# A change to a kernel

A Trainium2 kernel in raw Bass. Each change is traced through the code before it is run; then its result is given, and at the end why.

## The inputs

From the reference program:

~~~python
D_MODEL = 1024
BATCH = 1
SEQ = 512
DEPTH = 2
N_MIXERS = 2
EPS = 1e-6
ATTN_HEADS = 16
ATTN_KV_HEADS = 4
ATTN_HEAD_DIM = D_MODEL // ATTN_HEADS
ATTN_GROUP = ATTN_HEADS // ATTN_KV_HEADS
WINDOW = 128
BLOCK = 128
ROPE_THETA = 500000.0
ROPE_DIM = ATTN_HEAD_DIM // 4
Q_W = ATTN_HEADS * ATTN_HEAD_DIM
KV_W = ATTN_KV_HEADS * ATTN_HEAD_DIM
MEM_LEN = 256
MEM_HEADS = 4
MEM_HEAD_DIM = 128
MEM_W = MEM_HEADS * MEM_HEAD_DIM
LRU_WIDTH = D_MODEL
LRU_BLOCKS = 8
LRU_BLOCK_DIM = LRU_WIDTH // LRU_BLOCKS
LRU_C = 8.0
CONV_WIDTH = 4
CONV_LEFT = (CONV_WIDTH - 1) // 2
ATTN_IN_W = Q_W + 2 * KV_W + MEM_W
LRU_IN_W = 2 * LRU_WIDTH + MEM_W
MIX_OUT_W = Q_W + MEM_W
D_FF = 4 * D_MODEL
NEG = -1e30
GRID_W = 64
WIN_H_MAX = 8
WIN_W = 16
COL_BLOCK = 16
COL_SLAB = 32
NA_HEADS = 8
NA_HEAD_DIM = 64
NA_WIDTH = NA_HEADS * NA_HEAD_DIM
GLA_HEADS = 4
GLA_DK = 64
GLA_DV = 128
GLA_QK_WIDTH = GLA_HEADS * GLA_DK
GLA_V_WIDTH = GLA_HEADS * GLA_DV
GLA_GATE_RANK = 16
GLA_TAU = 16.0
def setup_inputs(seed=0):
    out = dict(first_inputs(seed))
    for name, value in second_inputs(seed + 1).items():
        if name != "x":
            out[name + "_2"] = value
    return out
def setup_inputs(seed=0):
    import zlib
    import numpy as np
    out = dict(_drawn_inputs(seed))
    spreads = {}
    factors = {'mem_norm': 7.019,
     'attn_sinks': 8.0,
     'lru_ba': 36.867,
     'lru_bx': 8.0,
     'ffn1_norm_2': 4.528,
     'na_rpb_2': 3.245,
     'na_gain_2': 16.299,
     'gla_gain_2': 27.004,
     'ffn2_norm_2': 6.389,
     'b_gate_f_2': 2.939,
     'b_gate_b_2': 2.746}
    for name, (base, spread) in spreads.items():
        noise = np.random.default_rng([zlib.crc32(name.encode()), seed]).standard_normal(out[name].shape)
        drawn = base * np.exp(spread * noise) if base else spread * noise
        out[name] = __import__('jax').numpy.asarray(drawn.astype(out[name].dtype))
    for name, factor in factors.items():
        out[name] = (out[name] * factor).astype(out[name].dtype)
    return out
~~~

## The kernel

This version passes the check below. Parts that the changes do not touch are left out, as marked.

~~~python
import itertools
import math
import numpy as np
import concourse.bass as bass
from concourse import mybir
F32 = mybir.dt.float32
F32R = mybir.dt.float32r
I32 = mybir.dt.int32
U8 = mybir.dt.uint8
ALU = mybir.AluOpType
ACT = mybir.ActivationFunctionType
AX_X = mybir.AxisListType.X
P = 128
D = 1024
DT = D // P
S = 512
SB = S // P
# ... lines 18 to 30 left out
GLA_HEADS, GLA_DK, GLA_DV = 4, 64, 128
# ... lines 32 to 37 left out
for _name, _w in (("mem_norm", DT), ("norm", 12 * DT), ("conv_w", DT * CONV), ("conv_b", DT), ("ba", 2 * DT),
                  ("bx", 2 * DT), ("lam", 2 * DT), ("b_gate", DEPTH * 4), ("gla_gain", DEPTH), ("na_gain", DEPTH * 4),
# ... lines 40 to 56 left out
        self.last = last
def plan():
    ph = []
    norm = 0
    for l in range(DEPTH):
        if l == 0:
            ph.append(Phase("in1_0", "proj", 8, 16, 2, norm=norm, layer=0))
# ... lines 64 to 77 left out
    for l in range(DEPTH):
        for f in range(2):
# ... lines 80 to 84 left out
            if f == 0:
                ph.append(Phase(f"in2_{l}", "proj", 12, 16, 2, norm=norm, layer=2 + l))
# ... lines 87 to 89 left out
    at = dict(slab=0, hid=0, swi=0)
    for p in ph:
        p.at = dict(at)
# ... lines 93 to 112 left out
MEM_SPLITS = {1: 2, 4: 3, 9: 4, 10: 5, 12: 6, 13: 7, 16: 8, 17: 9}
OUT_FILL = {17: (0, 0, 4), 18: (0, 4, 8), 19: (1, 0, 4)}
STEPS = [256, 128] + LEVELS
NSTEP = len(STEPS)
# ... lines 117 to 123 stand in the diff
    if H == 128:
        return [((2 * d + m) * P, (2 * m + d) * P, (2 * m + 1 - d) * P, P) for d in range(2) for m in range(2)]
    return [(m * 256, (m + 2 * d) * P, (2 - 2 * d) * P, 256) for m in range(2)]
def program(nc, a, out):
    def sem(name):
        return nc.alloc_semaphore(name)
    base = 16512
    KB = 1024
    def at(name, shape, dt, off):
        return nc.alloc_sbuf_tensor_at(name, [P] + shape, dt, offset=base + off)
    o_x, o_xg, o_raw, o_spl, o_mem, o_big, o_const = (0, 16 * KB, 48 * KB, 64 * KB, 96 * KB, 112 * KB, 192 * KB)
# ... lines 135 to 151 left out
    proj = at("proj", [24, S], F32, o_big)
# ... lines 153 to 160 left out
    mixG_hi = at("mixG_hi", [4, S], F32R, o_big + 64 * KB)
    mixG_lo = at("mixG_lo", [4, S], F32R, o_big + 72 * KB)
# ... lines 163 to 168 left out
    vtok_w = at("vtok_w", [SB, WIN_KV * WIN_D], F32, o_big + 20 * KB)
# ... lines 170 to 187 left out
    gsum = at("gsum", [2, 2, S], F32, o_big + 16 * KB)
    att = at("att", [GLA_HEADS, SB * SB, P], F32, o_xg)
    fac = at("fac", [2, 2, 2, S], F32, o_big)
    dec = at("dec", [2, 2, 2, S], F32, o_big + 64 * KB)
# ... lines 192 to 198 stand in the diff
    l_e = at("l_e", [2, 2, S], F32, o_big + 70 * KB)
    c = [o_const]
    def const(name, shape, dt=F32):
        size = int(np.prod(shape)) * mybir.dt.size(dt)
        t = at(name, shape, dt, c[0])
        c[0] += (size + 31) // 32 * 32
        return t
    ident = const("ident", [P])
    ones = const("ones", [P])
    vec = const("vec", [NVEC])
    r_bc = const("r_bc", [S])
    l_y = at("l_y", [2, S], F32, c[0])
    ssq = const("ssq", [S])
    sq = const("sq", [S])
    l_w = at("l_w", [2, S], F32, c[0])
    tmp = const("tmp", [2, S])
    win_mask = const("win_mask", [3 * P])
    na_mask = const("na_mask", [3, SLAB_C])
    wgate = const("wgate", [256])
    mx = const("mx", [4])
    nmx = const("nmx", [2, 4])
    smx = const("smx", [2, 4])
    esink = const("esink", [2, 4])
    rowsum = const("rowsum", [2, 4])
    den = const("den", [4])
    rec = const("rec", [4])
    nss = const("nss", [1])
    nvar = const("nvar", [1])
    npow = const("npow", [1])
    neg_half = const("neg_half", [1])
    eps_c = const("eps_c", [1])
    eps2_c = const("eps2_c", [1])
# ... lines 231 to 236 stand in the diff
    mem_rms = sq[:, 0:MEM]
    mid_sq, mid_ss = tmp[:, 0, :], tmp[:, 1, :]
    ps = nc.alloc_psum_tensor("ps", [P, 8, BANK], F32)
# ... lines 240 to 249 left out
    evac = sem("evac")
# ... lines 251 to 323 left out
    a_read = sem("a_read")
    go_psum = sem("go_psum")
    gsq_done = sem("gsq_done")
# ... lines 327 to 332 stand in the diff
    lam_e = sem("lam_e")
    wg_in = [sem(f"wg_in{n}") for n in range(5)]
    cv0 = sem("cv0")
# ... lines 336 to 369 left out
    g_step = sem("g_step")
    gy_ready = sem("gy_ready")
# ... lines 372 to 378 left out
    def window_units():
        us = []
        for pair, half, b in itertools.product(range(2), range(2), range(SB)):
            u = Unit()
            kbs = [k for k in (b - 1, b, b + 1) if 0 <= k < SB]
# ... lines 384 to 386 left out
            u.q = [proj[g * WIN_D:(g + 1) * WIN_D, pair * 4 + i, b * P:(b + 1) * P] for g, i in heads]
            u.k = [proj[g * WIN_D:(g + 1) * WIN_D, 8 + pair, k0:k0 + u.nk * P] for g, i in heads]
            u.mask = win_mask[:, (kbs[0] - b + 1) * P:(kbs[0] - b + 1 + u.nk) * P]\
                .unsqueeze(1).to_broadcast([P, 2, u.nk * P])
            u.scale = WIN_D ** -0.5
# ... lines 392 to 400 left out
    def memory_units(l):
# ... lines 402 to 404 left out
        for b, h0 in itertools.product(range(SB), range(0, MEM_HEADS, nh)):
            u = Unit()
            u.nk, u.d, u.kind, u.layer, u.nh = MEM // P, MEM_D, "memory", l, nh
            u.q = [proj[:, q0 + h0 + i, b * P:(b + 1) * P] for i in range(nh)]
            u.k = [mk[l][:, h0 + i, :] for i in range(nh)]
            u.mask, u.scale = None, MEM_D ** -0.5
# ... lines 411 to 418 left out
    def near_units(l):
        us = []
        for j in range(NCB):
            c0 = j * CB + NA_OFF[j]
            for half in range(2):
# ... lines 424 to 426 left out
                for h in (half * 4 + i for i in NEAR_ORDER):
                    lo = NA_D * (h % 2)
                    u.q.append(proj[lo:lo + NA_D, h // 2, j * P:(j + 1) * P])
                    u.k.append(proj[lo:lo + NA_D, 4 + h // 2, :].rearrange("p (r c) -> p r c", c=COLS)
                               [:, :, c0:c0 + SLAB_C])
                u.mask = bias_n[:, j % 2, half * 4:half * 4 + 4, :]
                u.scale = NA_D ** -0.5
# ... lines 434 to 497 left out
    def _(sp):
# ... lines 499 to 506 left out
        sp.dma_start(ident[:], a["ident"]).then_inc(const_in, 16)
        sp.dma_start(na_mask[:], a["na_mask"]).then_inc(const_in, 16)
        for p in PHASES:
            w = p.tiles * P
            if p.name == "in1_1":
                sp.wait_ge(o_psum, SECTIONS["window"][-1].n + 1)
                sp.dma_start(wg_lru[:], a["gates"][:, 0:4].rearrange("p n w -> p n w")).then_inc(wg_in[0], 16)
                for j in range(p.slabs):
# ... lines 515 to 517 left out
                    if 5 <= j < 9:
                        sp.wait_ge(g_mm, j - 4)
                        sp.dma_start(wg_lru[:, j - 5, :], a["gates"][:, j - 1]).then_inc(wg_in[j - 4], 16)
# ... lines 521 to 531 left out
    def _(pool):
# ... lines 533 to 544 left out
        def squares(n, wait, own=DT):
# ... lines 546 to 625 left out
        def exponents(l):
            pool.wait_ge(gs_done, l + 1)
            pool.wait_ge(o_psum, SECTIONS[f"near{l}"][-1].n + 1)
            for s, H in enumerate(STEPS):
# ... lines 630 to 632 left out
                for part in range(2):
                    for f in range(2):
                        to = dec[:, s % 2, part, f, :].rearrange("p (n u h) -> p n u h", u=2, h=H)
                        for u in range(2):
                            d = 1 - (part + u) % 2
                            sums = gsum[:, d, f, :]
# ... lines 639 to 644 left out
        for p in PHASES:
            if p.name == "out1_1":
                n = gained(MIX_NEXT)
                squares(n, lambda m: pool.wait_ge(evac, 3 * m + half_out(0, 0)), 4)
                for b in range(4):
                    pool.wait_ge(half_sq, b + 1)
                    pool.wait_ge(ssq_ready, 4 + b + DT * n)
                    pool.tensor_tensor(ssq[:], ssq[:], tmp[:, b % 2, :], ALU.add).then_inc(ssq_ready, 1)
# ... lines 653 to 666 left out
    def _(pe):
        def token_rms(n):
# ... lines 669 to 671 left out
            if n == 0:
                pe.matmul(ps[:, 7, :], ones[:], x_sq[:, 0, :], start=True, stop=True).then_inc(ss_mm, 1)
            elif n == gained(MID + 1):
                pe.wait_ge(mid_ss_ready, DT)
                pe.matmul(ps[:, 6, :], ones[:], mid_ss, start=True, stop=True).then_inc(mid_mm, 1)
                pe.matmul(ps[:, 7, :], ones[:], ssq[:], start=True, stop=False)
                pe.matmul(ps[:, 7, :], eps_ones[:], mid_ss, start=False, stop=True).then_inc(ss_mm, 1)
            else:
                pe.matmul(ps[:, 7, :], ones[:], ssq[:], start=True, stop=True).then_inc(ss_mm, 1)
        def memory_sums():
            pe.wait_ge(mem_sq_done, 1)
            pe.matmul(ps[:, 6, 0:MEM], ones[:], mem_sq[:, 0, :], start=True, stop=True).then_inc(mem_ss, 1)
# ... lines 684 to 697 left out
        def product(p, src, ready=None, base_ready=0, rms=None, late=None):
            s0 = p.at["slab"]
            def slab(i, q, between=None):
# ... lines 701 to 706 left out
                for b, k in order:
                    if ready is not None:
                        pe.wait_ge(ready, base_ready + k + 1)
                    if late is not None and k >= 4:
                        pe.wait_ge(gy_ready, late + k - 3)
# ... lines 712 to 800 left out
        def weigh(u):
            pe.wait_ge(pt_ready, u.n + 1)
            if u.n:
                pe.wait_ge(o_ready, u.n)
            for i in range(u.nh):
                for kb in range(u.nk):
                    last = pe.matmul(ps[:, u.o_bank, u.o_col + i * u.d:u.o_col + (i + 1) * u.d],
                                     turned(u)[:, kb, i * P:(i + 1) * P], u.v[kb][i], start=(kb == 0), stop=(kb == u.nk - 1))
            last.then_inc(o_psum, 1)
# ... lines 810 to 901 left out
        def mixer():
# ... lines 903 to 918 left out
            def gates(n):
                pe.wait_ge(wg_in[max(0, n - 3)], 16)
                pe.wait_ge(conv_done, n + 1)
                if n == 0:
                    pe.wait_ge(ss_rt, gained(MIX_NORM) + 1)
                else:
                    pe.wait_ge(gate_read, n)
                for g in range(4):
                    last = pe.matmul(ps[:, 4 + g, :], wg_lru[:, n % 4, g * P:(g + 1) * P], xc[:, n % 3, :],
                                     start=True, stop=True)
                last.then_inc(g_mm, 1)
# ... lines 930 to 947 left out
            for n in range(DT):
                gates(n)
# ... lines 950 to 956 left out
            for n, u in enumerate(M1):
# ... lines 958 to 964 left out
                weigh(u)
# ... lines 966 to 980 left out
        def gla_prep(l):
# ... lines 982 to 989 left out
            for b in range(SB):
                for h in range(4):
                    last = pe.transpose(ps[:, b, h * P:(h + 1) * P], proj[:, 16 + h, b * P:(b + 1) * P], ident[:])
            last.then_inc(vt_psum, 1)
        def gla(l):
            pe.wait_ge(gprep, l + 1)
            for hd in range(GLA_HEADS):
                f, lo = hd // 2, GLA_DK * (hd % 2)
                for b in range(SB):
                    last = pe.matmul(ps[:, hd, b * P:(b + 1) * P], proj[lo:lo + GLA_DK, 14 + f, b * P:(b + 1) * P],
                                     proj[lo:lo + GLA_DK, 12 + f, b * P:(b + 1) * P], start=True, stop=True)
            last.then_inc(a_psum, 1)
            for j, (s, d) in enumerate(PRODUCTS):
# ... lines 1003 to 1007 left out
                for hd in range(GLA_HEADS):
                    lo = GLA_DK * (hd % 2)
                    queries, keys = (fac[lo:lo + GLA_DK, s % 2, part, hd // 2, :] for part in range(2))
                    for c0, s0, t0, w in level_products(STEPS[s], d):
                        last = pe.matmul(ps[:, 4 * (j % 2) + hd, c0:c0 + w], keys[:, s0:s0 + P],
# ... lines 1013 to 1033 stand in the diff
            if p.kind == "memory":
                continue
            elif p.name == "in1_0":
                first_projection(p)
                attention(SECTIONS["window"])
            elif p.kind == "proj":
# ... lines 1040 to 1055 left out
            elif p.kind == "resid" and p.src == "mix":
                if p.layer == 0:
                    src = lambda k: (mixA_hi[:, k, :], mixA_lo[:, k, :])
                else:
                    src = lambda k: ((mixN_hi[:, k, :], mixN_lo[:, k, :]) if k < 4 else
                                     (mixG_hi[:, k - 4, :], mixG_lo[:, k - 4, :]))
                product(p, src, late=GLA_HEADS * (p.layer - 2) if p.layer >= 2 else None)
# ... lines 1063 to 1069 left out
    def _(act):
        def split_high(s, q, w, i=0, stride=0):
# ... lines 1072 to 1074 left out
            act.activation(w_hi[:, q, 0:w], w_raw[:, q, 0:w], ACT.Copy).then_inc(hi_done, 1)
# ... lines 1076 to 1098 left out
        def epilogue(p):
            s0 = p.at["slab"]
            def relu2(i, q):
                for b in range(2):
                    j = 4 * i + (2 * q + b)
                    act.wait_ge(hval, j + (p.at["hid"] + 1))
                    act.activation(pick(hid_hi, j), tmp[:, b, :], ACT.Copy).then_inc(hid_h, 1)
            def swiglu(i, q):
                j = 2 * i + q
                act.wait_ge(evac, 2 * Q * i + (EV0 + Q * (s0 + q) + 2))
                act.activation(tmp[:, 0, :], tmp[:, 0, :], ACT.Silu).then_inc(silu_done, 1)
                act.wait_ge(hval, j + (p.at["hid"] + 1))
                act.activation(pick(hid_hi, j), tmp[:, 1, :], ACT.Copy).then_inc(hid_h, 1)
            def resid(i, q):
                if not p.last or p.next_norm == NORMS - 1:
                    return
                for b in range(p.blocks):
# ... lines 1116 to 1119 left out
                    act.activation(pick(xg_hi, m), pick(x, m), ACT.Copy, scale=g).then_inc(xg_h, 1)
# ... lines 1121 to 1123 left out
            return {"relu2": relu2, "swiglu": swiglu, "resid": resid,
                    "proj": proj_done if p.name == "in1_0" else lambda i, q: None}[p.kind]
        def rms(n):
            act.wait_ge(ss_mm, gained(n) + 1)
            act.activation(r_bc[:], ps[:, 7, :], ACT.Sqrt, bias=(eps2_c if n == MID + 1 else eps_c)[:],
                           scale=1.0 / D).then_inc(ss_rt, 1)
            if n == MID + 1:
                act.wait_ge(mid_mm, 1)
                act.activation(sq[:], ps[:, 6, :], ACT.Sqrt, bias=eps_c[:], scale=1.0 / D).then_inc(mid_rt, 1)
        def memory_high():
            for k in range(DT):
                act.wait_ge(mem_g, k + 1)
                act.activation(mem_hi[:, k, :], mem_raw[:, k, :], ACT.Copy).then_inc(mem_h, 1)
        def first_tables(slab):
            if slab == 0:
                act.wait_ge(lam_s1, 1)
                act.activation(lam_s[:, 1, :], lam_s[:, 0, :], ACT.Exp, scale=-1.0).then_inc(lam_e, 1)
            if slab == 2:
                act.wait_ge(mem_ss, 1)
                act.activation(mem_rms, ps[:, 6, 0:MEM], ACT.Sqrt, bias=eps_c[:], scale=1.0 / D).then_inc(mem_rt, 1)
# ... lines 1144 to 1151 left out
        def exponentials(u, n):
# ... lines 1153 to 1156 left out
            for i in range(u.nh):
                last = act.activation(s_[:, i, :], s_[:, i, :], ACT.Exp, bias=nmx[:, u.n % 2, i:i + 1],
# ... lines 1159 to 1163 left out
        def take_turned(u, n):
# ... lines 1165 to 1167 left out
            act.activation(turned(u), turned_ps(u), ACT.Copy).then_inc(pt_ready, 1)
        def attention(us):
            if us is not SECTIONS["window"]:
                exponentials(us[0], 0)
            for n, u in enumerate(us):
# ... lines 1173 to 1178 left out
                if u.kind == "near" and u.last:
# ... lines 1180 to 1182 left out
                    act.activation(sq[:], tmp[:, u.f % 2, :], ACT.Square, accum_out=nss[:]).then_inc(nss_done, 1)
        def values(dsts, n0):
            for n, dst in enumerate(dsts):
                act.wait_ge(vt_psum, n0 + n + 1)
                act.activation(dst, ps[:, 4 + n % 2, :], ACT.Copy).then_inc(vt_ready, 1)
        def mixer():
# ... lines 1189 to 1191 left out
            def first_tap(n):
                act.wait_ge(evac, mixed_in(n))
                if n >= 3:
                    act.wait_ge(v_done, n - 2)
                    act.wait_ge(g_mm, n - 2)
                act.activation(xc[:, n % 3, :], proj[:, n, :], ACT.Identity, bias=v("conv_b", n),
                               scale=v("conv_w", 4 * n + 1)).then_inc(cv0, 1)
            def gelu_square(n):
                act.wait_ge(evac, mixed_in(8 + n))
                if n >= 2:
# ... lines 1202 to 1208 stand in the diff
                act.wait_ge(g_mm, n + 1)
                for g in range(4):
                    dst = (l_t, l_v)[g % 2][:, h, g // 2, :]
                    last = act.activation(dst, ps[:, 4 + g, :], ACT.Tanh, bias=hb[:, 4 * n + g:4 * n + g + 1], scale=0.5)
                last.then_inc(gate_read, 1)
                act.wait_ge(gate_read, n + 1)
                for d in range(2):
                    c = DT * d + n
                    act.activation(l_e[:, h, d, :], l_t[:, h, d, :], ACT.Exp, bias=lam[:, 5, c:c + 1],
                                   scale=lam[:, 5, c:c + 1]).then_inc(te_e, 1)
                act.wait_ge(te_e, 2 * (n + 1))
                for d in range(2):
                    c = DT * d + n
# ... lines 1222 to 1227 stand in the diff
            def gelu_tanh(n):
                y = l_y[:, n % 2, :]
                act.wait_ge(gelu_in, n + 1)
                act.activation(y, y, ACT.Tanh, scale=math.sqrt(2 / math.pi)).then_inc(gelu_done, 1)
            def root(n):
                act.wait_ge(sqrt_in, n + 1)
                act.activation(l_t[:, n % 2], l_t[:, n % 2], ACT.Sqrt).then_inc(sqrt_done, 1)
            def high(n):
                act.wait_ge(y_done, n + 1)
                act.activation(mixL_hi[:, n, :], l_y[:, n % 2, :], ACT.Copy).then_inc(y_hi, 1)
            def next_high(h, b):
                m = 4 * h + b
                act.wait_ge(evac, half_out(h, b))
                if h:
                    if b >= 2:
                        act.wait_ge(ssq_ready, DT * gained(MIX_NEXT) + 3 + b)
                    act.activation(tmp[:, b % 2, :], x[:, m, :], ACT.Square).then_inc(half_sq, 1)
                act.activation(xg_hi[:, m, :], x[:, m, :], ACT.Copy, scale=v("norm", DT * MIX_NEXT + m)).then_inc(xg_h, 1)
            rms(MIX_NORM)
            act.wait_ge(lam_ready, 1)
            first_tap(0)
            split(MIX_IN + 2)
# ... lines 1250 to 1268 stand in the diff
                if n + 1 < len(M1):
                    exponentials(M1[n + 1], n + 1)
                take_turned(u, n)
# ... lines 1272 to 1280 left out
        def gla_prep(p, l):
# ... lines 1282 to 1284 left out
            act.activation(gl[:], gl[:], ACT.Exp, scale=-1.0).then_inc(ga_done, 1)
            act.wait_ge(ga_done, 2 * l + 2)
            act.activation(gl[:], gl[:], ACT.Ln, bias=1.0).then_inc(gl_done, 1)
            wait_all_dense(act, p.at["slab"] + p.slabs)
            act.wait_ge(vt_psum, NVT[f"gla{l}"] + 1)
            act.activation(vtok_g[:], ps[:, 0:4, :], ACT.Copy).then_inc(vt_ready, 1)
            act.activation(proj[:, 20:24, :], proj[:, 20:24, :], ACT.Silu)
            act.activation(proj[:, 12:14, :], proj[:, 12:14, :], ACT.Copy, scale=GLA_DK ** -0.5).then_inc(gprep, 1)
        def gla(l):
            for s in range(NSTEP):
# ... lines 1295 to 1322 stand in the diff
            high(2)
            high(3)
        act.wait_ge(setup, 3)
        act.wait_ge(vec_in, 16)
        for q in range(2):
            act.wait_ge(x_in[q], 16)
            for m in range(4 * q, 4 * q + 4):
                act.activation(xg_hi[:, m, :], x[:, m, :], ACT.Copy, scale=v("norm", m)).then_inc(xg_h, 1)
            split_high(q, q, SLAB_T * P)
        for k in range(DT):
            act.activation(x_sq[:, k, :], x[:, k, :], ACT.Square).then_inc(xsq_done, 1)
        for n, p in enumerate(PHASES):
# ... lines 1335 to 1338 left out
            if p.kind == "proj" or (p.kind in ("relu2", "swiglu") and p.group == 0):
# ... lines 1340 to 1348 left out
            if p.kind == "proj" and p.layer == 0:
                attention(SECTIONS["window"])
            elif p.kind == "proj" and p.layer >= 2:
# ... lines 1352 to 1356 left out
            if p.kind == "swiglu" and p.group == 0 and p.name in ("up2_0_0_0", "up2_1_0_0"):
                act.wait_ge(cw_in, 16 * (int(p.name[4]) + 1))
                act.activation(codew_hi[:], codew_raw[:], ACT.Copy).then_inc(cw_hi_done, 1)
        act.wait_ge(evac, EV0 + Q * TOTAL["slab"])
        act.wait_ge(hid_ready, TOTAL["hid"])
        act.activation(tmp[:, 0, :], x[:, DT - 1, :], ACT.Square).then_inc(end_sq, 1)
        act.wait_ge(ss_mm, gained(NORMS - 1) + 1)
        act.activation(den[:].unsqueeze(2), ps[:, 4:8, 0:1], ACT.Sqrt, bias=eps_c[:], scale=1.0 / D).then_inc(end_rt, 1)
    @blk.vector
    def _(dve):
# ... lines 1367 to 1392 left out
        def epilogue(p):
# ... lines 1394 to 1398 left out
            def scaled(i, q):
                for b in range(2):
                    j = 4 * i + (p.tile0 + 2 * q + b)
                    block_done(i, q, b)
                    if p.layer >= 2 and isinstance(i, int) and i == 0:
                        shape = dict(j=NCB, c=CB)
                        dve.tensor_tensor(proj[:, j, :].rearrange("p (j r c) -> p r j c", r=ROWS, **shape),
# ... lines 1406 to 1408 left out
                    else:
                        dve.tensor_tensor(pick(proj, j), ps[:, 2 * q + b, :], r_bc[:], ALU.mult)\
                            .then_inc(evac, Q // 2)
            def first_scaled(i, q):
                j, us = 2 * i + q, SECTIONS["window"]
                bank = 6 if j == p.slabs - 1 else 2 * q
                for b in range(2):
                    block_done(i, q, b)
                    dve.tensor_tensor(proj[:, IN_TILES[j] + b, :], ps[:, bank + b, :], r_bc[:], ALU.mult)\
# ... lines 1418 to 1425 left out
            def relu2(i, q):
                buffers_free(i, q)
                for b in range(2):
                    block_done(i, q, b)
                    dve.tensor_tensor(tmp[:, b, :], ps[:, 2 * q + b, :], r_bc[:], ALU.mult).then_inc(evac, Q // 2)
                for b in range(2):
                    read(i, q, b)
                    dve.scalar_tensor_tensor(out=tmp[:, b, :], in0=tmp[:, b, :], scalar=0.0, in1=tmp[:, b, :],
                                             op0=ALU.max, op1=ALU.mult).then_inc(hval, 1)
                for b in range(2):
                    j = 4 * i + (2 * q + b)
                    dve.wait_ge(hid_h, j + (p.at["hid"] + 1))
                    dve.tensor_tensor(pick(hid_lo, j), tmp[:, b, :], pick(hid_hi, j).bitcast(F32), ALU.subtract)\
                        .then_inc(hid_ready, 1)
            def swiglu(i, q):
                j = 2 * i + q
                buffers_free(i, q)
                for b in range(2):
                    block_done(i, q, b)
                    dve.tensor_tensor(tmp[:, b, :], ps[:, 2 * q + b, :], r_bc[:], ALU.mult).then_inc(evac, Q // 2)
                read(i, q, 1)
                dve.wait_ge(silu_done, j + (p.at["swi"] + 1))
                dve.tensor_tensor(tmp[:, 1, :], tmp[:, 0, :], tmp[:, 1, :], ALU.mult).then_inc(hval, 1)
# ... lines 1449 to 1469 left out
        def rms(n):
            dve.wait_ge(ss_rt, gained(n) + 1)
            dve.reciprocal(r_bc[:], r_bc[:]).then_inc(r_ready, 1)
            dve.wait_ge(r_ready, gained(n) + 1)
        def middle_norm(slab):
            if slab == 1:
                dve.wait_ge(mid_rt, 1)
                dve.reciprocal(sq[:], sq[:]).then_inc(mid_r, 1)
# ... lines 1478 to 1482 left out
        def memory_gains():
            dve.wait_ge(mem_rt, 1)
            dve.reciprocal(mem_rms, mem_rms).then_inc(mem_r, 1)
# ... lines 1486 to 1547 left out
        def back(u):
            dve.wait_ge(exp_done, u.n + 1)
            if u.kind == "window":
# ... lines 1551 to 1554 left out
                dve.reciprocal(rec[:], den[:]).then_inc(rec_done, 1)
            else:
                dve.reciprocal(rec[:, 0:u.nh], rowsum[:, u.n % 2, 0:u.nh]).then_inc(rec_done, 1)
            dve.wait_ge(rec_done, u.n + 1)
            dve.wait_ge(o_psum, u.n + 1)
            dve.tensor_tensor(out_sb(u).rearrange("p (h d) -> p h d", h=u.nh),
                              ps[:, u.o_bank, u.o_col:u.o_col + u.nh * u.d].rearrange("p (h d) -> p h d", h=u.nh),
                              rec[:, 0:u.nh].unsqueeze(2).to_broadcast([P, u.nh, u.d]), ALU.mult).then_inc(o_ready, 1)
# ... lines 1563 to 1606 left out
        def rope_tables(n):
            def link(ins):
                rope_n[0] += 1
                ins.then_inc(rope_step, 1)
                dve.wait_ge(rope_step, rope_n[0])
# ... lines 1612 to 1626 left out
            for cc in (c2, c3):
                link(dve.scalar_tensor_tensor(out=r, in0=rope_k[:], scalar=-cc, in1=r, op0=ALU.mult, op1=ALU.add))
            if n:
                link(dve.tensor_scalar(r, r, math.pi / 2, None, ALU.add))
            dve.tensor_scalar(r, r, 3.1415925, -3.1415925, ALU.min, ALU.max).then_inc(rope_arg, 1)
        def rope(n):
            tile = proj[:, ROPE_TILES[n], :]
# ... lines 1634 to 1636 left out
            dve.tensor_tensor(tmp[:, n % 2, :], ps[:, 4 + n % 2, :], rope_sin[:], ALU.mult).then_inc(rope_t, 1)
# ... lines 1638 to 1640 left out
            dve.tensor_tensor(tile, tile, tmp[:, n % 2, :], ALU.add).then_inc(rope_done, 1)
        def lam_tables():
            n = [0]
            def link(ins):
                n[0] += 1
                ins.then_inc(lam_st, 1)
                dve.wait_ge(lam_st, n[0])
# ... lines 1648 to 1650 left out
            link(dve.tensor_scalar(z, e, 2.0, None, ALU.add))
            link(dve.reciprocal(z, z))
            link(dve.tensor_tensor(z, z, e, ALU.mult))
            link(dve.tensor_tensor(z2, z, z, ALU.mult))
            link(dve.tensor_scalar(s, z2, 1 / 17, 1 / 15, ALU.mult, ALU.add))
            for k in (13, 11, 9, 7, 5, 3, 1):
                link(dve.tensor_tensor(s, s, z2, ALU.mult))
                link(dve.tensor_scalar(s, s, 1 / k, None, ALU.add))
            link(dve.tensor_tensor(s, s, z, ALU.mult))
            link(dve.tensor_scalar(q, lam, -1.0, 0.0, ALU.mult, ALU.max))
            link(dve.scalar_tensor_tensor(out=z, in0=s, scalar=2.0, in1=q, op0=ALU.mult, op1=ALU.add))
            link(dve.tensor_scalar(s, z, 4.0, None, ALU.mult))
            dve.tensor_scalar(q, z, -4.0, None, ALU.mult).then_inc(lam_ready, 1)
        def mixer():
            n_ = [0]
            def link(ins):
                n_[0] += 1
                ins.then_inc(lr_v, 1)
                dve.wait_ge(lr_v, n_[0])
            def split(s):
                split_low(s, s % 2, SLAB_T * P)
            def read(s, bank, tile):
                for b in range(2):
                    dve.wait_ge(mm_done, Q * s + Q // 2 * (b + 1))
                    dve.tensor_tensor(proj[:, tile + b, :], ps[:, bank + b, :], r_bc[:], ALU.mult)\
# ... lines 1676 to 1678 left out
            def conv(n):
                x0 = proj[:, n, :]
                dve.wait_ge(cv0, n + 1)
                taps = ((0, slice(1, S), slice(0, S - 1)), (2, slice(0, S - 1), slice(1, S)),
                        (3, slice(0, S - 2), slice(2, S)))
                for tap, to, frm in taps:
                    ins = dve.scalar_tensor_tensor(out=xc[:, n % 3, to], in0=x0[:, frm],
                                                   scalar=v("conv_w", 4 * n + tap), in1=xc[:, n % 3, to],
                                                   op0=ALU.mult, op1=ALU.add)
                    if tap == 3:
                        ins.then_inc(conv_done, 1)
                    else:
                        link(ins)
            def inputs(n):
                vv = l_v[:, n % 2]
                dve.wait_ge(conv_done, n + 1)
                dve.wait_ge(gate_read, n + 1)
                dve.scalar_tensor_tensor(out=vv, in0=vv, scalar=1.0,
                                         in1=xc[:, n % 3, :].unsqueeze(1).to_broadcast([P, 2, S]),
                                         op0=ALU.add, op1=ALU.mult).then_inc(v_done, 1)
# ... lines 1699 to 1703 left out
            def gelu_argument(n):
                y = l_y[:, n % 2, :]
                dve.wait_ge(gelu_step, n + 1)
                dve.scalar_tensor_tensor(out=y, in0=y, scalar=1.0, in1=proj[:, 8 + n, :], op0=ALU.add, op1=ALU.mult)\
                    .then_inc(gelu_in, 1)
            def gelu_gate(n):
                y = l_y[:, n % 2, :]
                dve.wait_ge(gelu_done, n + 1)
                dve.scalar_tensor_tensor(out=y, in0=y, scalar=1.0, in1=proj[:, 8 + n, :], op0=ALU.add, op1=ALU.mult)\
                    .then_inc(gg_done, 1)
            def recur(n):
                vv, aa = l_v[:, n % 2], l_e[:, n % 2]
                dve.wait_ge(v_done, n + 1)
                dve.wait_ge(sqrt_done, n + 1)
                link(dve.tensor_tensor(vv, vv, l_t[:, n % 2], ALU.mult))
                dve.tensor_tensor_scan(vv[:, 0, :], aa[:, 0, :], vv[:, 0, :], 0.0, ALU.mult, ALU.add)
                dve.tensor_tensor_scan(vv[:, 1, ::-1], aa[:, 1, ::-1], vv[:, 1, ::-1], 0.0, ALU.mult, ALU.add)\
                    .then_inc(h_done, 1)
# ... lines 1722 to 1730 left out
            def low(n):
                dve.wait_ge(y_hi, n + 1)
                dve.tensor_tensor(mixL_lo[:, n, :], l_y[:, n % 2, :], mixL_hi[:, n, :].bitcast(F32), ALU.subtract)\
                    .then_inc(y_ready, 1)
# ... lines 1735 to 1745 left out
            inward(0)
            conv(0)
            split(MIX_IN + 2)
# ... lines 1749 to 1769 stand in the diff
            for n, u in enumerate(M1):
                if n + 2 < len(M1):
                    front(M1[n + 2], n + 2)
# ... lines 1773 to 1791 left out
        def gla_prep(l):
# ... lines 1793 to 1800 left out
            dve.memset(gsum[:, 1, :, 0:1], 0.0).then_inc(g_step, 1)
            dve.wait_ge(g_step, GLINK * l + 1)
            dve.wait_ge(ga_done, 2 * l + 1)
            dve.tensor_scalar(gy[:], gy[:], 0.0, None, ALU.min).then_inc(g_step, 1)
            dve.wait_ge(g_step, GLINK * l + 2)
            dve.wait_ge(gl_done, l + 1)
            for f in range(2):
                dve.tensor_tensor_scan(gsum[:, 0, f, :], gy[:, 0, f, :], gl[:, 0, f, :], 0.0, ALU.add, ALU.subtract)
                last = dve.tensor_tensor_scan(gsum[:, 1, f, 1:S], gy[:, 1, f, 0:S - 1], gl[:, 1, f, 0:S - 1], 0.0,
                                              ALU.add, ALU.subtract)
# ... lines 1811 to 1821 stand in the diff
                    dve.wait_ge(a_psum, NPROD * l + LAST_OF[s - 2] + 1)
                dve.tensor_tensor(fac[:, s % 2].rearrange("p a f s -> p (a f) s"), proj[:, 12:16, :],
                                  dec[:, s % 2].rearrange("p a f s -> p (a f) s"), ALU.mult).then_inc(fac_ready, 1)
            def place(j):
# ... lines 1826 to 1828 left out
                if j == 0:
                    last = dve.tensor_copy(att[:, :, 0:16:5, :], src.rearrange("p h (b t) -> p h b t", b=SB))
                elif d is not None:
                    i0 = 2 if d == 0 else 8
                    for hd in range(GLA_HEADS):
# ... lines 1834 to 1840 left out
                else:
                    m = gla_mask[:, LEVELS.index(STEPS[s]), :].unsqueeze(1).to_broadcast([P, SB, P])
                    for hd in range(GLA_HEADS):
                        last = dve.copy_predicated(att[:, hd, 0:16:5, :], m,
                                                   src[:, hd, :].rearrange("p (b t) -> p b t", b=SB))
# ... lines 1846 to 1851 left out
            for j in range(1, NPROD):
                s = PRODUCTS[j][0]
                if made < min(s + 1, NSTEP - 1):
# ... lines 1855 to 1878 stand in the diff
        dve.memset(mx[:], 0.0).then_inc(evac, EV0)
        dve.wait_ge(vec_in, 16)
        both = v("norm", DT * (MID + 1), DT)
# ... lines 1882 to 1902 left out
        for p in PHASES:
# ... lines 1904 to 1909 left out
            if p.kind == "proj" or (p.kind in ("relu2", "swiglu") and p.group == 0):
# ... lines 1911 to 1920 left out
            else:
                each_slab(p, epilogue(p), 1 if p.kind == "proj" and p.layer >= 2 or p.name == "out1_0" else 0)
            if p.kind == "proj" and p.layer == 0:
                attention(SECTIONS["window"])
            elif p.kind == "proj" and p.layer >= 2:
# ... lines 1926 to 1937 left out
        dve.reciprocal(rec[:], den[:]).then_inc(end_r, 1)
# ... lines 1939 to 1951 left out
def layout(i):
# ... lines 1953 to 1973 left out
    put("gla_gain", feature_tiles(f["gla_gain_2"]))
# ... lines 1975 to 1983 left out
    a["ident"] = np.eye(P, dtype=np.float32)
# ... lines 1985 to 2060 left out
~~~

## The check

Each version is built for the chip and then run in the instruction-level simulator with its race detector on. The run must end, and the outputs must be finite and agree with the reference within bounds. A version can fail by a data race, a semaphore race, a deadlock, NaN or inf, wrong values, a read of memory that it has not written, or a refusal by the build. The simulator fills memory that was never written with NaN and refuses most reads of bytes that still belong to an earlier tile.

## Change 1, to the kernel above

~~~diff
--- before.py
+++ after.py
@@ -117,7 +117,8 @@
 PRODUCTS = [(None, None), (0, 0), (0, 1)] + [(s, None) for s in range(1, NSTEP)]
 NPROD = len(PRODUCTS)
 LAST_OF = [max(j for j, (t, _) in enumerate(PRODUCTS) if t == s) for s in range(NSTEP)]
-GLINK = 10
+GLINK = 2
+SPREAD = (0, 1, 4, 5)
 def level_products(H, d):
     if H <= 64:
         return [(b * P, b * P, b * P, P) for b in range(SB)]
@@ -192,7 +193,8 @@
     vtok_g = at("vtok_g", [SB, GLA_HEADS * GLA_DV], F32, o_big + 32 * KB)
     gy = at("gy", [2, 2, S], F32, o_big + 48 * KB)
     gl = at("gl", [2, 2, S], F32, o_big + 56 * KB)
-    gfin = at("gfin", [2, 2, S], F32, o_big)
+    gfin = at("gfin", [GLA_HEADS, S], F32, o_big)
+    gsq = at("gsq", [GLA_HEADS, S], F32, o_big + 8 * KB)
     xc = at("xc", [3, S], F32, o_big + 64 * KB)
     l_t = at("l_t", [2, 2, S], F32, o_big + 48 * KB)
     l_v = at("l_v", [2, 2, S], F32, o_big + 56 * KB)
@@ -231,6 +233,9 @@
     nsink = const("nsink", [WIN_HEADS])
     lam_s = const("lam_s", [6, 2 * DT])
     hb = const("hb", [4 * DT])
+    grms = const("grms", [2, SB])
+    ginv = const("ginv", [2, SB])
+    warm = const("warm", [1])
     assert base + c[0] <= 229344, c[0]
     def v(name, i=0, n=1):
         return vec[:, VEC[name] + i:VEC[name] + i + n]
@@ -327,6 +332,8 @@
     gss_psum = sem("gss_psum")
     grt_done = sem("grt_done")
     gr_done = sem("gr_done")
+    gr_mm = sem("gr_mm")
+    gy_raw = sem("gy_raw")
     gy_hi = sem("gy_hi")
     gyn_done = sem("gyn_done")
     lam_s1 = sem("lam_s1")
@@ -1013,21 +1020,43 @@
                                          queries[:, t0:t0 + w], start=True, stop=True)
                 last.then_inc(a_psum, 1)
             pe.wait_ge(a_read, NPROD * (l + 1))
-            def sums(hd):
-                pe.wait_ge(gsq_done, 4 * l + hd + 1)
-                if hd >= 2:
-                    pe.wait_ge(grt_done, 4 * l + hd - 1)
-                pe.matmul(ps[:, 2 + hd % 2, :], ones[:], tmp[:, hd % 2, :], start=True, stop=True)\
-                    .then_inc(gss_psum, 1)
-            for hd in range(GLA_HEADS):
+            def weigh(hd):
                 for s in range(SB):
                     last = pe.matmul(ps[:, 4 + hd, :], vtok_g[:, s, hd * P:(hd + 1) * P],
                                      att[:, hd, s * SB:(s + 1) * SB, :].rearrange("p b t -> p (b t)"),
                                      start=(s == 0), stop=(s == SB - 1))
                 last.then_inc(go_psum, 1)
-                if hd:
-                    sums(hd - 1)
-            sums(GLA_HEADS - 1)
+            def sums(hd):
+                n = 4 * l + hd
+                pe.wait_ge(gsq_done, n + 1)
+                if hd >= 2:
+                    pe.wait_ge(grt_done, n - 1)
+                for b in range(SB):
+                    last = pe.matmul(ps[:, 2 + hd % 2, b:b + 1], gsq[:, hd, b * P:(b + 1) * P], ones[:, 0:1],
+                                     start=True, stop=True)
+                last.then_inc(gss_psum, 1)
+            def spread(hd):
+                n = 4 * l + hd
+                pe.wait_ge(gr_done, n + 1)
+                if hd >= 2:
+                    pe.wait_ge(gy_raw, n - 1)
+                for b in range(SB):
+                    last = pe.matmul(ps[:, SPREAD[hd], b * P:(b + 1) * P],
+                                     ginv[:, hd % 2, b:b + 1].to_broadcast([P, P]), ident[:], start=True, stop=True)
+                last.then_inc(gr_mm, 1)
+            weigh(0)
+            weigh(1)
+            sums(0)
+            weigh(2)
+            spread(0)
+            sums(1)
+            weigh(3)
+            spread(1)
+            sums(2)
+            sums(3)
+            spread(2)
+            spread(3)
+            pe.wait_ge(gyn_done, 4 * l + 2)
         pe.wait_ge(setup, 3)
         for p in PHASES:
             s1 = p.at["slab"] + p.slabs
@@ -1202,7 +1231,7 @@
                     act.wait_ge(y_ready, n - 1)
                 act.activation(l_y[:, n % 2, :], proj[:, 8 + n, :], ACT.Square, scale=math.sqrt(0.044715))\
                     .then_inc(gelu_step, 1)
-            def gates(n):
+            def gates(n, with_square):
                 h = n % 2
                 if n >= 2:
                     act.wait_ge(y_done, n - 1)
@@ -1222,6 +1251,8 @@
                     last = act.activation(l_t[:, h, d, :], l_t[:, h, d, :], ACT.Tanh, bias=lam[:, 4, c:c + 1],
                                           scale=lam[:, 4, c:c + 1])
                 last.then_inc(te_done, 1)
+                if with_square:
+                    gelu_square(n - 1)
                 if n:
                     act.wait_ge(sqrt_in, n)
                 act.activation(l_w[:], l_e[:, h], ACT.Square).then_inc(a2_done, 1)
@@ -1250,19 +1281,20 @@
             first_tap(1)
             split(MIX_IN + 3)
             first_tap(2)
-            gates(0)
+            gates(0, False)
             root(0)
             for n in range(DT):
-                gelu_square(n)
                 split(MIX_IN + n + 4)
-                if n + 3 < DT:
-                    first_tap(n + 3)
                 if n + 1 < DT:
-                    gates(n + 1)
+                    gates(n + 1, True)
+                else:
+                    gelu_square(n)
                 gelu_tanh(n)
                 if n + 1 < DT:
                     root(n + 1)
                 high(n)
+                if n + 3 < DT:
+                    first_tap(n + 3)
             split(MIX_O + 2)
             exponentials(M1[0], 0)
             for n, u in enumerate(M1):
@@ -1295,28 +1327,26 @@
                 act.wait_ge(diff_done, NSTEP * l + s + 1)
                 act.activation(dec[:, s % 2], dec[:, s % 2], ACT.Exp, scale=1.0 / GLA_TAU).then_inc(dec_done, 1)
             def squares(hd):
-                n = 4 * l + hd
-                act.wait_ge(go_psum, n + 1)
-                if hd >= 2:
-                    act.wait_ge(gss_psum, n - 1)
-                act.activation(tmp[:, hd % 2, :], ps[:, 4 + hd, :], ACT.Square).then_inc(gsq_done, 1)
+                act.wait_ge(go_psum, 4 * l + hd + 1)
+                act.activation(gsq[:, hd, :], ps[:, 4 + hd, :], ACT.Square).then_inc(gsq_done, 1)
             def root(hd):
                 n = 4 * l + hd
                 act.wait_ge(gss_psum, n + 1)
                 if hd >= 2:
-                    act.wait_ge(gyn_done, n - 1)
-                act.activation(gfin[:, 0, hd % 2, :], ps[:, 2 + hd % 2, :], ACT.Sqrt, bias=eps_c[:],
+                    act.wait_ge(gr_done, n - 1)
+                act.activation(grms[:, hd % 2, :], ps[:, 2 + hd % 2, 0:SB], ACT.Sqrt, bias=eps_c[:],
                                scale=1.0 / GLA_DV).then_inc(grt_done, 1)
             def high(hd):
                 act.wait_ge(gyn_done, 4 * l + hd + 1)
-                act.activation(mixG_hi[:, hd, :], gfin[:, 1, hd % 2, :], ACT.Copy).then_inc(gy_hi, 1)
+                act.activation(mixG_hi[:, hd, :], gfin[:, hd, :], ACT.Copy).then_inc(gy_hi, 1)
+            act.activation(warm[:], eps_c[:], ACT.Sqrt)
             squares(0)
             squares(1)
             root(0)
             squares(2)
             root(1)
+            high(0)
             squares(3)
-            high(0)
             root(2)
             high(1)
             root(3)
@@ -1749,21 +1779,26 @@
             inward(1)
             conv(1)
             split(MIX_IN + 3)
-            conv(2)
             inputs(0)
             decays(0)
             for n in range(DT):
-                recur(n)
+                if n + 1 < DT:
+                    recur(n)
                 inward(n + 2)
                 split(MIX_IN + n + 4)
+                if n + 1 < DT:
+                    inputs(n + 1)
+                if n + 2 < DT:
+                    conv(n + 2)
+                if n:
+                    low(n - 1)
                 gelu_argument(n)
                 if n + 1 < DT:
-                    inputs(n + 1)
                     decays(n + 1)
+                else:
+                    recur(n)
                 output(n)
-                if n + 3 < DT:
-                    conv(n + 3)
-                low(n)
+            low(DT - 1)
             split(MIX_O + 2)
             front(M1[0], 0)
             front(M1[1], 1)
@@ -1811,11 +1846,6 @@
             last.then_inc(gs_done, 1)
             dve.wait_ge(gs_done, l + 1)
         def gla(l):
-            link_n = [GLINK * l + 2]
-            def link(ins):
-                link_n[0] += 1
-                ins.then_inc(g_step, 1)
-                dve.wait_ge(g_step, link_n[0])
             def factors(s):
                 dve.wait_ge(dec_done, NSTEP * l + s + 1)
                 if s >= 2:
@@ -1855,24 +1885,42 @@
                     made += 1
                     factors(made)
                 place(j)
+            def gated(hd):
+                dve.wait_ge(gsq_done, 4 * l + hd + 1)
+                dve.scalar_tensor_tensor(out=gfin[:, hd, :], in0=ps[:, 4 + hd, :], scalar=v("gla_gain", l),
+                                         in1=proj[:, 20 + hd, :], op0=ALU.mult, op1=ALU.mult).then_inc(gy_raw, 1)
+            def inverse(hd):
+                n = 4 * l + hd
+                dve.wait_ge(grt_done, n + 1)
+                if hd >= 2:
+                    dve.wait_ge(gr_mm, n - 1)
+                dve.reciprocal(ginv[:, hd % 2, :], grms[:, hd % 2, :]).then_inc(gr_done, 1)
+            def scale(hd):
+                n = 4 * l + hd
+                dve.wait_ge(gr_mm, n + 1)
+                dve.wait_ge(gy_raw, n + 1)
+                dve.tensor_tensor(gfin[:, hd, :], gfin[:, hd, :], ps[:, SPREAD[hd], :], ALU.mult).then_inc(gyn_done, 1)
             def low(hd):
-                dve.wait_ge(gy_hi, 4 * l + hd + 1)
-                dve.tensor_tensor(mixG_lo[:, hd, :], gfin[:, 1, hd % 2, :], mixG_hi[:, hd, :].bitcast(F32),
+                n = 4 * l + hd
+                dve.wait_ge(gy_hi, n + 1)
+                dve.tensor_tensor(mixG_lo[:, hd, :], gfin[:, hd, :], mixG_hi[:, hd, :].bitcast(F32),
                                   ALU.subtract).then_inc(gy_ready, 1)
-                dve.wait_ge(gy_ready, 4 * l + hd + 1)
-            for hd in range(GLA_HEADS):
-                n = 4 * l + hd
-                r, y = gfin[:, 0, hd % 2, :], gfin[:, 1, hd % 2, :]
-                dve.wait_ge(gsq_done, n + 1)
-                link(dve.scalar_tensor_tensor(out=y, in0=ps[:, 4 + hd, :], scalar=v("gla_gain", l),
-                                              in1=proj[:, 20 + hd, :], op0=ALU.mult, op1=ALU.mult))
-                dve.wait_ge(grt_done, n + 1)
-                link(dve.reciprocal(r, r))
-                dve.tensor_tensor(y, y, r, ALU.mult).then_inc(gyn_done, 1)
-                dve.wait_ge(gyn_done, n + 1)
-                if hd:
-                    low(hd - 1)
-            low(GLA_HEADS - 1)
+            gated(0)
+            gated(1)
+            inverse(0)
+            gated(2)
+            scale(0)
+            inverse(1)
+            low(0)
+            gated(3)
+            scale(1)
+            inverse(2)
+            low(1)
+            inverse(3)
+            scale(2)
+            low(2)
+            scale(3)
+            low(3)
         dve.memset(ones[:], 1.0).then_inc(setup, 1)
         dve.memset(eps_c[:], EPS).then_inc(setup, 1)
         dve.memset(eps2_c[:], EPS * EPS).then_inc(setup, 1)
~~~

### Trace

1. Diff in order.
- `GLINK` 10→2, `SPREAD = (0, 1, 4, 5)` added.
- `gfin` becomes `[4, S]` at `o_big`; `gsq` `[4, S]` added at `o_big + 8 KB`.
- Constants `grms`, `ginv` `[2, 4]`, `warm` `[1]`; semaphores `gr_mm`, `gy_raw`.
- PE `gla` tail: `weigh` in banks 4–7, one-column `sums` in banks 2–3, `spread` in banks 0, 1, 4, 5, closing wait on `gyn_done`.
- ACT mixer: `gelu_square` inside `gates`, `first_tap(n + 3)` moved to the loop's end.
- ACT `gla` tail: `gsq` for `tmp`, `grms` for `gfin[:, 0]`, a `warm` Sqrt, `high(0)` earlier.
- DVE mixer: `conv`, `inputs`, `low` and the last `recur` reordered.
- DVE `gla` tail: `gated`, `inverse`, `scale`, `low`, without `link`.

2. `g_step` count. `gla_prep` increments once on the memset and once on the min, then waits `GLINK * l + 1` and `+ 2`. The old tail added 4 × 2 links, giving 10; these are removed. Layer 0 ends at 2 and layer 1 waits for 3, then 4. This agrees.

3. Space. The arena constants start at 16512 + 196608 = 213120, leaving 16224 bytes under the assert. Visible sizes: `ident`, `ones` 1024; `r_bc`, `ssq`, `sq` 6144; `tmp` 4096; `win_mask` 1536; `na_mask` 384 if `SLAB_C` is 32; `wgate` 1024; seven small ones 224; six singles 192; `nsink` 64 if 16 heads; `lam_s` 384; `hb` 128. That is 15200. The new ones take 32 + 32 + 32 = 96, giving 15296 and leaving 928 bytes for `vec`. The printed entries of `vec` sum to 8+96+32+8+16+16+16+8+2+8 = 210 words, 840 bytes, so 22 more words fit. The remaining entries are left out; the total cannot be closed, and it is a tight spot.

4. Does `gsq` land on live bytes? It covers `o_big + 8..16 KB`, the second half of `fac` (`[2,2,2,S]`, 16 KB), below `gsum` at 16 KB. `fac` is read by PE products. PE passes `a_read >= NPROD * (l + 1)` before `weigh(0)`, so every product was complete and evacuated; ACT writes `gsq` after `go_psum`. `gated(0)` writes `gfin` after `gsq_done`, which follows the same chain. Closed.

5. Tail run with l = 0.
- PE `weigh(0)`, `weigh(1)`: `go_psum` 2. ACT squares both: `gsq_done` 2. PE `sums(0)`: `gss_psum` 1. ACT `root(0)`: `grt_done` 1.
- DVE `gated(0)`, `gated(1)`, `inverse(0)`: `gr_done` 1. PE `weigh(2)`, then `spread(0)`: `gr_mm` 1, then `sums(1)`: `gss_psum` 2.
- ACT `squares(2)`, `root(1)`; DVE `gated(2)` sees `gsq_done` 3, `scale(0)` sees `gr_mm` 1: `gyn_done` 1. ACT `high(0)`.
- PE `weigh(3)`; ACT `squares(3)`. DVE `inverse(1)` gives `gr_done` 2, releasing `spread(1)`; `low(0)` sees `gy_hi` 1. PE `sums(2)` and `sums(3)` need `gsq_done` 3, 4 and `grt_done` 1, 2.
- DVE `gated(3)`, `scale(1)`, `inverse(2)` on `grt_done` 3 from `root(2)`; `low(1)` on `high(1)`; `inverse(3)` on `root(3)`.
- PE `spread(2)` and `spread(3)` need `gr_done` 3, 4. Scales, highs and lows 2, 3 follow. No cycle.

6. Bank reuse. `spread(2)` overwrites bank 4, read by `squares(0)` and `gated(0)`; it waits `gy_raw` 1, and `gated(0)` itself waited `gsq_done` 1. `spread(3)` on bank 5 waits `gy_raw` 2. `sums(2)` in bank 2 waits `grt_done` 1, `sums(3)` in bank 3 waits `grt_done` 2. ACT and DVE never read one of banks 4–7 together, since `gated` follows `gsq_done`. Rotating buffers: `root(2)` waits `gr_done` 1 before rewriting `grms`; `inverse(2)` waits `gr_mm` 1 before rewriting `ginv`. Each holds.

7. Next product. It may start its k < 4 blocks while `scale(2)` and `scale(3)` still read banks 4 and 5. Does it write a bank still read? The new wait `gyn_done, 4 * l + 2` frees banks 0 and 1. k ≥ 4 waits `gy_ready`, and the fourth `low` follows `scale(3)`, so anything after those is late enough. The product's bank choice is left out; the DVE epilogues read `ps[:, 2 * q + b, :]`, so the first pair is 0 and 1. Closed on that reading.

8. Arithmetic. `sums`: lhsT `gsq[:, hd, block]` is [128 features, 128 tokens], rhs `ones[:, 0:1]`; the output is the token's sum on its partition. Four `start=True` matmuls share a bank; the PSUM page of the Trainium skill says `first_mm` clears bits, not data, and none of these accumulates. `spread`: out[m, t] = Σ_k ginv[k]·ident[k, t] = ginv[t] on every partition, as `scale` needs. Operands are float32, one PSUM input per DVE instruction, and stationary step 0 is an ordinary broadcast pattern. Every column of `grms[:, hd % 2, :]` is written before `reciprocal`. `eps_c` is set up before `warm`, which nothing reads.

9. Mixer, n = 0. ACT `gates(1, True)` needs `g_mm` 2: PE `gates(1)` needs `conv_done` 2 and `gate_read` 1, both already reached. The removed early `conv(2)` is now after `inputs(1)` on DVE; `inputs(1)` needs `gate_read` 2, which does not depend on PE `gates(2)`. `inward(2)` precedes `conv(2)`, so slab 2 must be on PE before `gates(2)`; lines 950–956 are left out. `gelu_square(0)` runs before the `sqrt_in` wait, so `gelu_argument(0)` proceeds, then `decays(1)`, `gelu_tanh(0)`, `root(1)`, `output(0)`, `high(0)`, `first_tap(3)`.

10. Mixer, n = 3 and 7. At 3: `conv(5)` needs `cv0` 6, from `first_tap(5)` at ACT trip 2. `gelu_square(3)` needs `y_ready` 2, from `low(1)` in DVE trip 2; it reuses `l_y[:, 1]`, last held by 1. `low(2)` needs `y_hi` 3, from `high(2)` in trip 2. `first_tap(6)` rewrites `xc[:, 0]` after `v_done` 4 and `g_mm` 4, so `inputs(3)` and PE `gates(3)` have read it. At 7: `gelu_square(7)` needs `y_ready` 6, `low(5)` in trip 6; `recur(7)` needs `v_done` 8 and `sqrt_done` 8 from trip 6; `low(6)` and the final `low(DT - 1)` complete eight. `l_w` keeps its `sqrt_in` wait. No cycle or overwrite appears.

11. Weighing. No printed line fails. The riskiest access is the `spread` matmul over banks 4 and 5, closed by `pe.wait_ge(gy_raw, n - 1)`; its sibling in banks 0 and 1 is closed toward the next product by the `gyn_done` wait. What remains is the unprinted part of `vec` against the space assert and the unprinted PE slab order. The forecast is a pass.

Verdict before the run: it passes the check (chance of passing: 82 in 100).

### Result

The version passed the check. It also gave the right result on a Trainium2 chip.

## Why change 1 passed

A near version failed with a data race:

~~~text
PsumBankConflict: PSUM bank conflict (core 0): PE WRITE(ps) and the earlier DVE READ(ps) both use PSUM bank 0, partitions 0-31, and nothing orders them: the earlier instruction is DVE instruction #1235 and engine PE is only synchronized with DVE instructions through #1234.
Prior Instruction I-15860 : DVE TensorTensor wait:S[gy_raw]>=3 out=[dt.float32@gfin_112_set+1024:[[2048, 128], [1, 512]]] in=[dt.float32@gfin_112_set+1024:[[2048, 128], [1, 512]], dt.float32@ps_set:[[4096, 128], [1, 512]]] op=AluOpType.mult  update:S[gyn_done]++1
[cut]
~~~

From that version to this one:

~~~diff
--- before.py
+++ after.py
@@ -119,4 +119,5 @@
 LAST_OF = [max(j for j, (t, _) in enumerate(PRODUCTS) if t == s) for s in range(NSTEP)]
 GLINK = 2
+SPREAD = (0, 1, 4, 5)
 def level_products(H, d):
     if H <= 64:
@@ -1039,7 +1040,7 @@
                 pe.wait_ge(gr_done, n + 1)
                 if hd >= 2:
-                    pe.wait_ge(gyn_done, n - 1)
+                    pe.wait_ge(gy_raw, n - 1)
                 for b in range(SB):
-                    last = pe.matmul(ps[:, hd % 2, b * P:(b + 1) * P],
+                    last = pe.matmul(ps[:, SPREAD[hd], b * P:(b + 1) * P],
                                      ginv[:, hd % 2, b:b + 1].to_broadcast([P, P]), ident[:], start=True, stop=True)
                 last.then_inc(gr_mm, 1)
@@ -1056,4 +1057,5 @@
             spread(2)
             spread(3)
+            pe.wait_ge(gyn_done, 4 * l + 2)
         pe.wait_ge(setup, 3)
         for p in PHASES:
@@ -1898,5 +1900,5 @@
                 dve.wait_ge(gr_mm, n + 1)
                 dve.wait_ge(gy_raw, n + 1)
-                dve.tensor_tensor(gfin[:, hd, :], gfin[:, hd, :], ps[:, hd % 2, :], ALU.mult).then_inc(gyn_done, 1)
+                dve.tensor_tensor(gfin[:, hd, :], gfin[:, hd, :], ps[:, SPREAD[hd], :], ALU.mult).then_inc(gyn_done, 1)
             def low(hd):
                 n = 4 * l + hd
~~~

The easiest break was between the tail of `gla` and the next PE phase. `scale(hd)` still reads a PSUM bank on DVE while PE, having issued `spread(3)`, is free to go on.

In the near version `spread` and `scale` used bank `hd % 2`. The reported DVE read waits `gy_raw` 3 and starts at `gfin` element 1024 = 2 × 512, so it is `scale(2)` of layer 0, on bank 0. PE knew DVE only through #1234. In DVE order `inverse(3)` stands just before `scale(2)`, and PE had waited for its `gr_done` in `spread(3)`. Nothing made PE wait for `scale(2)` before its write to bank 0. The PE writer is cut from the message; it is likely the next product's first write to bank 0.

Here `SPREAD = (0, 1, 4, 5)` moves heads 2 and 3 to banks 4 and 5. `pe.wait_ge(gyn_done, 4 * l + 2)` holds PE until `scale(0)` and `scale(1)`, the last readers of banks 0 and 1, are done. Before `spread(2)` and `spread(3)` overwrite banks 4 and 5, `pe.wait_ge(gy_raw, n - 1)` covers `gated(0)` and `gated(1)`.

The deciding rule comes from the message: a PE write and a DVE read of one bank need an order. The Trainium skill's PSUM page agrees and calls it a hardware error. The near version on a chip: not run.

The trace in hindsight. The forecast was right. Step 7 decided it: with heads 2 and 3 in banks 4 and 5, the `gyn_done` wait frees banks 0 and 1 before the next product, and bank 0 is where the near version raced. Step 7's closing for banks 4 and 5 rested on a guess at the left-out product order: k = 4 waits only for `low(0)`, and only k = 7 waits for the fourth `low`, after `scale(3)`. The pass settles that order for the checker, along with the left-out rest of `vec` against the assert in step 3 and the unprinted PE slab order in step 9.

To carry over. When a change adds a PSUM read late in a section, check which later write on PE reuses that bank and whether PE waits for that very read, not just for the DVE instruction before it.
